# A change to a kernel

A Trainium2 kernel in raw Bass. Each change is traced through the code before it is run; then its result is given, and at the end why.

## The inputs

From the reference program:

~~~python
D_MODEL = 1024
BATCH = 1
SEQ = 256
DEPTH = 1
MEM_LEN = 256
MOBA_HEADS = 8
MOBA_HEAD_DIM = 64
MOBA_BLOCK = 256
MOBA_TOPK = 3
FOX_HEADS = 8
FOX_HEAD_DIM = 64
MEM_HEADS = 4
MEM_HEAD_DIM = 128
Q_BLOCK = 128
ROPE_THETA = 500000.0
ROPE_FRACTION_DIV = 4
N_BRANCHES = 3
D_FF = ((-((-8 * D_MODEL) // 3)) + 255) // 256 * 256
NORM_EPS = 1e-6
MOBA_WIDTH = MOBA_HEADS * MOBA_HEAD_DIM
FOX_WIDTH = FOX_HEADS * FOX_HEAD_DIM
MEM_WIDTH = MEM_HEADS * MEM_HEAD_DIM
IN_SIZES = (MOBA_WIDTH,) * 3 + (FOX_WIDTH,) * 3 + (FOX_HEADS, MEM_WIDTH) + (D_MODEL,) * N_BRANCHES
D_IN = sum(IN_SIZES)
DEPTH_2 = 2
N_MIXERS = 4
N_HEADS = 8
HEAD_DIM = D_MODEL // N_HEADS
ROPE_THETA_2 = 10000.0
HG_CHUNK = 64
DA_HALF = HEAD_DIM // 2
NSA_GROUPS = 2
NSA_HPG = N_HEADS // NSA_GROUPS
CMP_BLOCK = 32
CMP_STRIDE = 16
SLC_BLOCK = 64
SLC_TOPK = 16
WINDOW = 512
NSA_Q_BLOCK = 64
D_FF_2 = 2816
N_EXPERTS = 8
TOP_K = 2
D_FF_EXPERT = 3584
MOE_BLOCK = 128
LN_EPS = 1e-5
NEG = -1e30
FORCE = 1e9
def setup_inputs(seed=0):
    out = dict(first_inputs(seed))
    for name, value in second_inputs(seed + 1).items():
        if name != "x":
            out[name + "_2"] = value
    return out
def setup_inputs(seed=0):
    import zlib
    import numpy as np
    out = dict(_drawn_inputs(seed))
    spreads = {}
    factors = {'g_q_moba': 3.436,
     'g_k_moba': 3.294,
     'g_q_fox': 2.888,
     'g_k_fox': 3.195,
     'g_q_mem': 7.426,
     'g_k_mem': 5.38,
     'g_mem': 3.672,
     'hg_lb_2': 8.0,
     'hg_norm_g_2': 8.0,
     'da_norm_g_2': 8.0}
    for name, (base, spread) in spreads.items():
        noise = np.random.default_rng([zlib.crc32(name.encode()), seed]).standard_normal(out[name].shape)
        drawn = base * np.exp(spread * noise) if base else spread * noise
        out[name] = jnp.asarray(drawn.astype(out[name].dtype))
    for name, factor in factors.items():
        out[name] = (out[name] * factor).astype(out[name].dtype)
    return out
~~~

## The kernel

This version passes the check below. Parts that the changes do not touch are left out, as marked.

~~~python
import math
from contextlib import ExitStack
import numpy as np
import concourse.bass as bass
from concourse import mybir
F32 = mybir.dt.float32
FR = mybir.dt.float32r
U16 = mybir.dt.uint16
BF16 = mybir.dt.bfloat16
ALU = mybir.AluOpType
ACT = mybir.ActivationFunctionType
AX = mybir.AxisListType
D = 1024
S = 256
FF = 2816
FFE = 3584
NE = 8
NEG = -1e30
# ... lines 19 to 28 stand in the diff
C_RM = 384
C_RD = 448
# ... lines 31 to 38 stand in the diff
    r = np.arange(128)
    c[:, C_ID:C_ID + 128] = np.eye(128)
    c[:, C_TRIU:C_TRIU + 128] = r[:, None] <= r[None, :]
    c[:, C_CAUS:C_CAUS + 128] = np.where(r[None, :] > r[:, None], NEG, 0.0)
# ... lines 43 to 46 left out
    pos = np.arange(S, dtype=np.float32)
# ... lines 48 to 51 left out
    for t in range(2):
        a = ang[128 * t:128 * t + 128]
        c[:, C_RM + 32 * t:C_RM + 32 * t + 32] = np.concatenate([np.cos(a), np.cos(a), -np.sin(a), np.sin(a)], 1)
# ... lines 55 to 60 stand in the diff
class Stream:
    def __init__(self, e, own):
        self.e, self.own, self.n, self.seen = e, own, 0, {}
    def wait_ge(self, s, v):
        if v > 0 and self.seen.get(s.name, 0) < v:
            self.seen[s.name] = v
            self.e.wait_ge(s, v)
    def step(self, instruction):
        instruction.then_inc(self.own, 1)
        self.n += 1
        return self.own, self.n
class Banks:
# ... lines 73 to 75 left out
        self.full, self.out, self.last = {}, {}, [None] * 8
    def put(self, name, b, full=None, out=None):
        if full is None:
            self.n_full[b] += 1
            full = (self.s_full[b], self.n_full[b])
        if out is None:
            self.n_out[b] += 1
            out = (self.s_out[b], self.n_out[b])
        self.full[name], self.out[name], self.last[b] = full, out, out
        return full[0]
def build(nc, I, table, out):
    ctx = ExitStack()
    with ctx:
        def sb(name, shape, dt=F32):
            return ctx.enter_context(nc.sbuf_tensor(name, shape, dt))
        ring = sb("ring", [128, NSLOT, 4096])
        H = sb("H", [128, 2, D])
        XH = sb("XH", [128, 8, S], FR)
        XL = sb("XL", [128, 8, S], FR)
        HH, HL = (x[:, :, :].rearrange("p a n -> p (a n)").rearrange("p (t d) -> p t d", t=2) for x in (XH, XL))
        CT = sb("CT", [128, C_KEEP])
        with ExitStack() as part:
            LEVM = part.enter_context(nc.sbuf_tensor("LEVM", [128, 1024], U16))
        PO = sb("PO", [128, 2, CAP], FR)
# ... lines 100 to 107 left out
        LAMB = sb("LAMB", [128, 256])
        BFG = sb("BFG", [128, 8])
        WFG = sb("WFG", [128, 8, 8])
# ... lines 111 to 118 stand in the diff
            AR1 = part.enter_context(nc.sbuf_tensor("AR1", [128, 18 * 1024], F32))
            YH = part.enter_context(nc.sbuf_tensor("YH", [128, 4, S], FR))
            YL = part.enter_context(nc.sbuf_tensor("YL", [128, 4, S], FR))
# ... lines 122 to 124 left out
            AR3 = part.enter_context(nc.sbuf_tensor("AR3", [128, 14 * 1024 + 512], F32))
        with ExitStack() as part:
# ... lines 127 to 135 stand in the diff
                LZ = part2.enter_context(nc.sbuf_tensor("LZ", [128, 2, D], F32))
                LT = part2.enter_context(nc.sbuf_tensor("LT", [128, 4, 512], F32))
            EH = pt("EH", [128, 8, CAP], FR)
            EL = pt("EL", [128, 8, CAP], FR)
# ... lines 140 to 145 stand in the diff
            return ctx.enter_context(nc.semaphore(name))
        s_ring = [sem(f"s_ring{i}") for i in range(NSLOT + 1)]
        s_full = [sem(f"s_full{i}") for i in range(8)]
        s_out = [sem(f"s_out{i}") for i in range(8)]
        s_hi, s_lo, s_used = sem("s_hi"), sem("s_lo"), sem("s_used")
        s_colh, s_cols = sem("s_colh"), sem("s_cols")
        s_ms, s_rs, s_z, s_za = sem("s_ms"), sem("s_rs"), sem("s_z"), sem("s_za")
        s_ssq, s_ss1, s_sq = sem("s_ssq"), sem("s_ss1"), sem("s_sq")
        s_gn, s_rope = sem("s_gn"), sem("s_rope")
        s_tanh, s_mgp, s_mg = sem("s_tanh"), sem("s_mgp"), sem("s_mg")
# ... lines 156 to 162 stand in the diff
        s_gth, s_gg, s_ggp, s_osq, s_od = (sem(n) for n in ("s_gth", "s_gg", "s_ggp", "s_osq", "s_od"))
        s_lam, s_lme, s_rx, s_ru, s_mix, s_dsq, s_doo = (sem(n) for n in ("s_lam", "s_lme", "s_rx", "s_ru", "s_mix", "s_dsq", "s_doo"))
        s_hh, s_hl, s_rt, s_rte, s_mk, s_one, s_most, s_pos, s_gw = (sem(n) for n in ("s_hh", "s_hl", "s_rt", "s_rte", "s_mk", "s_one", "s_most", "s_pos", "s_gw"))
        s_po, s_eh, s_el, s_pot, s_zh, s_zl, s_add, s_h8 = (sem(n) for n in ("s_po", "s_eh", "s_el", "s_pot", "s_zh", "s_zl", "s_add", "s_h8"))
        s_pe, s_act, s_dve, s_pool = sem("s_pe"), sem("s_act"), sem("s_dve"), sem("s_pool")
        o_p2, o_mm, o_mv, o_act, o_dve = sem("o_p2"), sem("o_mm"), sem("o_mv"), sem("o_act"), sem("o_dve")
        o_w = [sem(f"o_w{i}") for i in range(3)]
        banks = Banks(s_full, s_out)
        T = {}
        ident = CT[:, C_ID:C_ID + 128]
        triu = CT[:, C_TRIU:C_TRIU + 128]
# ... lines 174 to 180 stand in the diff
        def cols(name, c0, c1):
# ... lines 182 to 189 stand in the diff
                for c in range(0, n, 512):
                    m = min(512, n - c)
                    ls += [cols(g, c, c + m), cols(u, c, c + m)] + held
                    held = [rows(d, c // 128, (c + m) // 128)]
# ... lines 194 to 204 left out
        WL_E += [cols("da_w_out_2", 0, 512), cols("da_w_out_2", 512, 1024)]
# ... lines 206 to 215 stand in the diff
        SLOT = [i % NSLOT for i in range(N_PRE)]
        for m in range(len(WL_M)):
            SLOT.append(NSLOT if m % 4 == 3 else (N_PRE + m % 4) % NSLOT)
        USE = [SLOT[0:i].count(SLOT[i]) for i in range(len(WL))]
        BEFORE = [max((j for j in range(i) if SLOT[j] == SLOT[i]), default=-1) for i in range(len(WL))]
        PIECES, PLACE, AFTER, LAST_OF = [], [], [], []
# ... lines 222 to 242 left out
        def piece(k):
            i, t0, t1 = PIECES[k]
            n = WL[i][4]
            m = (t1 - t0) * n
            b, at = PLACE[k]
            return slot(i)[:, t0 * n:t1 * n], HIS[b][:, at:at + m], LOS[b][:, at:at + m]
        def slot(i):
            return ring[:, SLOT[i], :] if SLOT[i] < NSLOT else ring4[:, :]
# ... lines 251 to 253 left out
        LEVS = AR1[:, 4096:5120]
        GATE = [ar(AR1, 2048, 2, D), ar(AR1, 0, 2, D), ar(AR1, 0, 2, D)]
        MRG = ar(AR1, 4096, 2, D)
        QT = {n: ar(AR1, 6144 + 1024 * i, 4, S) for i, n in enumerate(("qm", "km", "qf", "kf", "qc", "kc"))}
# ... lines 258 to 289 left out
        for s, at in enumerate([("km", 0), ("km", 2), ("vm", 0), ("vm", 2), ("g20", 0), ("g20", 2)]):
# ... lines 291 to 293 left out
        for s, at in enumerate([("g00", 0), ("g00", 2), ("g01", 0), ("g01", 2), ("b0", 0), ("b0", 2), ("g10", 0), ("g10", 1), ("g10", 2), ("g10", 3)]):
# ... lines 295 to 321 left out
        def pe_program(e):
            pe = Stream(e, s_pe)
            at = [0]
            def room(b):
                if banks.last[b] is not None:
                    pe.wait_ge(*banks.last[b])
            def next_piece(name, key):
                k = at[0]
                at[0] += 1
                i, t0, t1 = PIECES[k]
                assert WL[i][:2] == (name, key), (WL[i][:2], name, key)
                pe.wait_ge(s_lo, k + 1)
                _, hi, lo = piece(k)
                return hi.rearrange("p (t n) -> p t n", t=t1 - t0), lo.rearrange("p (t n) -> p t n", t=t1 - t0), (s_used, k + 1)
            def mm3(o, xh, xl, wh, wl, start, stop):
                e.matmul(o, xh, wh, start=start, stop=False)
                e.matmul(o, xh, wl, start=False, stop=False)
                return e.matmul(o, xl, wh, start=False, stop=stop)
            def turn4(b, src, name, **kw):
                for j in range(3):
                    e.transpose(PS[b][:, 128 * j:128 * j + 128], src[:, 128 * j:128 * j + 128], ident)
                e.transpose(PS[b][:, 384:512], src[:, 384:512], ident).then_inc(banks.put(name, b, **kw), 1)
# ... lines 344 to 726 left out
            for i, n in enumerate(DA_ITEMS):
                c0 = 1024 * ("q", "k", "v").index(n[1]) + 512 * int(n[2])
# ... lines 729 to 737 left out
            room(4)
            pe.wait_ge(s_one, 1)
            pe.wait_ge(s_mk, 1)
# ... lines 741 to 814 stand in the diff
                pe.wait_ge(s_zl, 2 * ex + q + 1)
                pe.wait_ge(s_pot, 2 * ex + 1)
                e.matmul(PS[b][:, :], POT[:, tt, :], ZH[:, cs], start=True, stop=False)
                e.matmul(PS[b][:, :], POT[:, tt, :], ZL[:, cs], start=False, stop=True).then_inc(banks.put(("cb", ex, k), b, out=(s_add, 4 * ex + k + 1)), 1)
            for q in range(2):
                gather(0, q)
# ... lines 821 to 848 stand in the diff
            pe = Stream(e, s_pe)
            def mm(o, l, r, a, b):
                return e.matmul(o, l, r, start=a, stop=b)
            pe.wait_ge(s_add, 4 * NE)
            for ex in range(NE):
                pe.wait_ge(o_p2, ex + 2)
# ... lines 855 to 881 left out
                for k in range(4):
                    tt, cs = k // 2, slice(512 * (k % 2), 512 * (k % 2) + 512)
                    mm(PS[k][:, :], P2T[:, tt, :], ZO[:, cs], True, True).then_inc(o_mm, 1)
                pe.wait_ge(o_mv, 9 * ex + 9)
        def act_program(e):
# ... lines 887 to 900 left out
            def piece_done():
                done[0] += 1
                split_to(done[0] + 3)
# ... lines 904 to 1105 left out
            def pieces_done(n):
                for _ in range(n):
                    piece_done()
# ... lines 1109 to 1232 left out
            for tt in range(2):
# ... lines 1234 to 1237 left out
                e.activation(HH[:, tt, :], H[:, tt, :], ACT.Copy).then_inc(s_hh, 1)
            a.wait_ge(s_rt, 1)
            for tt in range(2):
                e.activation(E2[:, tt:tt + 1], MX8[:, tt, 1:2], ACT.Exp, bias=NM8[:, tt:tt + 1])
            for tt in range(2):
                e.activation(LG8[:, tt, :], LG8[:, tt, :], ACT.Exp, bias=NM8[:, tt:tt + 1]).then_inc(s_rte, 1)
# ... lines 1244 to 1296 stand in the diff
            for tt in range(2):
# ... lines 1298 to 1314 left out
        def dve_program(e):
            v = Stream(e, s_dve)
            at = [0]
            def split_to(k):
                while at[0] <= min(k, NP - 1):
                    n = at[0]
                    at[0] += 1
                    src, hi, lo = piece(n)
# ... lines 1323 to 1325 left out
            def pieces_done(n=1):
                for _ in range(n):
                    done[0] += 1
                    split_to(done[0] + 2)
# ... lines 1330 to 1787 left out
            tri = CT[:, C_TRI8:C_TRI8 + 64].rearrange("p (a b) -> p a b", a=8)
            for tt in range(2):
                oth = LG8[:, tt, :].unsqueeze(1).to_broadcast([128, 8, 8])
                own = LG8[:, tt, :].unsqueeze(2).to_broadcast([128, 8, 8])
# ... lines 1792 to 1798 left out
            e.tensor_scalar(NM8, MX8[:, :, 0], -1.0, None, ALU.mult).then_inc(s_rt, 1)
            t = v.step(e.tensor_reduce(MK, C4, AX.X, ALU.add))
            v.wait_ge(*t)
            e.tensor_scalar(MK, MK, 2.0, None, ALU.is_lt).then_inc(s_mk, 1)
# ... lines 1803 to 1839 stand in the diff
                    v.wait_ge(*banks.full["cb", ex - 1, 3])
                e.tensor_copy(POT[:, :, :], PS[7][:, 0:256].rearrange("p (a n) -> p a n", a=2)).then_inc(s_pot, 1)
                e.tensor_copy(GS[ex], PS[7][:, 256:257]).then_inc(s_pot, 1)
            def down_out(ex):
                v.wait_ge(s_pot, 2 * ex + 2)
                for q in range(2):
# ... lines 1846 to 1852 stand in the diff
                if ex:
                    v.wait_ge(s_add, 4 * (ex - 1) + k + 1)
                e.tensor_tensor(x, x, PS[b][:, :], ALU.add).then_inc(s_add, 1)
# ... lines 1856 to 1860 left out
            v.wait_ge(s_rte, 2)
            t = v.step(e.tensor_scalar(E2, E2, 1.0, None, ALU.add))
            v.wait_ge(*t)
            t = v.step(e.reciprocal(E2, E2))
# ... lines 1865 to 1899 stand in the diff
                v.wait_ge(s_add, 4 * (NE - 1) + k + 1)
# ... lines 1901 to 1907 stand in the diff
            for tt, c in ((0, 0), (0, 1), (1, 0)):
                gain_rows(3, tt, c)
# ... lines 1910 to 1916 stand in the diff
                for tt in range(2):
                    t = e.tensor_scalar(P2[:, tt, :], iota, POS2[:, tt, ex:ex + 1], None, ALU.is_equal)
                t.then_inc(o_p2, 1)
# ... lines 1920 to 1943 left out
        def pool_program(e):
# ... lines 1945 to 2064 left out
            e.memset(ONES_M, 1.0).then_inc(s_one, 1)
# ... lines 2066 to 2068 left out
            inverse_root("ln3")
            gain_rows(3, 1, 1)
# ... lines 2071 to 2093 stand in the diff
        def sp_second(e):
            q = Stream(e, s_pe)
            q.wait_ge(s_add, 4 * NE)
            for ex in range(NE):
                for c in range(7):
                    k = 7 * ex + c
                    for i, (name, n0, n1) in enumerate((("moe_w_gate_2", 512 * c, 0), ("moe_w_up_2", 512 * c, 0), ("moe_w_down_2", 4 * c, 4))):
                        src = I[f"{name}.{ex}"].rearrange("(t p) n -> p t n", p=128)
                        src = src[:, n0:n0 + n1, :] if n1 else src[:, :, n0:n0 + 512]
                        if k:
                            x0, c0 = divmod(k - 1, 7)
# ... lines 2105 to 2119 left out
        QD, KD = ar(AR3, 0, 8, S), ar(AR3, 2048, 8, S)
# ... lines 2121 to 2153 left out
        LP, LS, LE, NL = sm(128), sm(2), sm(2), sm(1)
        DRS = [[sm(2), sm(2)] for _ in range(8)]
        DMX, DNM, DRI = ([[sm(2), sm(2)] for _ in range(4)] for _ in range(3))
        C4 = LP.rearrange("p (t a b) -> p t a b", t=2, a=8)
# ... lines 2158 to 2163 stand in the diff
        XO = LZ[:, 0, :].rearrange("p (k n) -> p k n", k=8)
        ZO = LZ[:, 1, :]
# ... lines 2166 to 2169 left out
        POS2 = HID[:, 1, 8:24].rearrange("p (a n) -> p a n", a=2)
# ... lines 2171 to 2173 left out
        def _(e):
            pe_program(e)
        @block.scalar
        def _(e):
            act_program(e)
        @block.vector
        def _(e):
            dve_program(e)
        @block.gpsimd
        def _(e):
            pool_program(e)
        @block.sync
        def _(e):
# ... lines 2187 to 2197 left out
    arrays, I = {}, {}
# ... lines 2199 to 2202 left out
        elif name in _ROWS:
# ... lines 2204 to 2208 left out
        I[name] = ap
# ... lines 2210 to 2214 left out
    table = nc.dram_tensor("in_table", c.shape, F32, kind="ExternalInput").ap()
# ... lines 2216 to 2219 left out
~~~

## The check

Each version is built for the chip and then run in the instruction-level simulator with its race detector on. The run must end, and the outputs must be finite and agree with the reference within bounds. A version can fail by a data race, a semaphore race, a deadlock, NaN or inf, wrong values, a read of memory that it has not written, or a refusal by the build. The simulator fills memory that was never written with NaN and refuses most reads of bytes that still belong to an earlier tile. The race detector takes semaphore waits and drains, with what follows from them, as order. Queue order serves between TensorE's matmuls and transposes, except in the row-tile case below; on another engine it does not order a compute instruction's write after an earlier compute instruction's read, whatever the distance. It also counts as data races, when nothing orders them, two engines on one PSUM bank and 32-partition quadrant, reads included; two matmuls from different row tiles of one tiling mode into one bank and quadrant; and two Pool instructions in which different Q7 cores both read or both write the same 16 partitions, the cores being counted from each operand's start partition. A wait on an engine's compute instruction covers its earlier compute instructions. Most reads of SBUF or PSUM bytes last written under another tensor's name are refused, padding included.

## Change 1, to the kernel above

~~~diff
--- before.py
+++ after.py
@@ -19,10 +19,13 @@
 ALPHA = 4.0 ** 0.25
 LAM_INIT = 0.8 - 0.6 * math.exp(-0.3)
 NSLOT = 3
-CH = 896
+CH = 512
 NCH = FFE // CH
 CAP = 128
 LIM = 128
+LIM_L = 64
+RANK = (0, 5, 1, 2, 6, 3, 4, 7)
+LIGHT = (1, 4, 7)
 C_ID = 0
 C_TRIU = 128
 C_CAUS = 256
@@ -31,8 +34,9 @@
 C_TRI8 = 704
 C_IOTA = 768
 C_LEV = 896
+C_LAST = 1920
 C_KEEP = C_LEV
-C_END = 1920
+C_END = 2112
 V_MIX, V_MEM, V_FFN, V_LNG, V_LNB, V_QF, V_KF, V_QC, V_KC, V_LB = 0, 8, 16, 24, 56, 88, 89, 90, 91, 92
 def constant_table():
     c = np.zeros((128, C_END), np.float32)
@@ -55,6 +59,8 @@
         a = ang2[128 * t:128 * t + 128]
         c[:, C_RD + 128 * t:C_RD + 128 * t + 128] = np.concatenate([np.cos(a), np.cos(a), -np.sin(a), np.sin(a)], 1)
     c[:, C_IOTA:C_IOTA + 128] = np.where(r < LIM, r, -999)[None, :]
+    c[:, C_LAST:C_LAST + 128] = np.where(r % 64 < LIM_L, r % 64, -999)[None, :]
+    c[:, C_LAST + 128:C_LAST + 192] = r[:, None] % 64 == np.arange(64)[None, :]
     i = np.arange(8)
     c[:, C_TRI8:C_TRI8 + 64] = (i[None, :] < i[:, None]).astype(np.float32).reshape(1, 64)
     return c
@@ -111,8 +117,9 @@
         WRT = sb("WRT", [128, 8, 8])
         W8 = [sb(f"W8{i}", [128, 8, 8], FR) for i in range(4)]
         CNT = sb("CNT", [1, 1], mybir.dt.int32)
+        EID = sb("EID", [1, 8], mybir.dt.int32)
         MH = sb("MH", [128, 8])
-        SM = sb("SM", [128, 1024])
+        SM = sb("SM", [128, 1008])
         WHB = [sb(f"WHB{i}", [128, 2048], FR) for i in range(2)]
         WLB = [sb(f"WLB{i}", [128, 2048], FR) for i in range(2)]
         with ExitStack() as part:
@@ -127,9 +134,10 @@
             def pt(name, shape, dt=F32):
                 return part.enter_context(nc.sbuf_tensor(name, shape, dt))
             HID = pt("HID", [128, 2, CH])
+            UB = pt("UB", [128, CH])
+            SGT = pt("SGT", [128, 256])
             HTH = pt("HTH", [128, 2, 512], FR)
             HTL = pt("HTL", [128, 2, 512], FR)
-            EHT, ELT = (x[:, :, :].rearrange("p a n -> p (a n)") for x in (HTH, HTL))
             WHX = [pt(f"WHX{i}", [128, 2048], FR) for i in range(2)]
             WLX = [pt(f"WLX{i}", [128, 2048], FR) for i in range(2)]
             with ExitStack() as part2:
@@ -140,6 +148,7 @@
             ZH = pt("ZH", [128, D], FR)
             ZL = pt("ZL", [128, D], FR)
             ring4 = pt("ring4", [128, 4096])
+            CT2 = pt("CT2", [128, 192])
         P8 = ctx.enter_context(nc.psum_tensor("PS", [128, 4096], F32))
         PS = [P8[:, 512 * b:512 * b + 512] for b in range(8)]
         def sem(name):
@@ -156,7 +165,8 @@
         s_nm, s_pv, s_yh = sem("s_nm"), sem("s_pv"), sem("s_yh")
         s_const, s_w8, s_sel, s_lga, s_lg, s_levm = (sem(n) for n in ("s_const", "s_w8", "s_sel", "s_lga", "s_lg", "s_levm"))
         s_tab, s_x, s_mem, s_vec, s_bc, s_ln, s_outd, s_lvt, s_pset = (sem(n) for n in ("s_tab", "s_x", "s_mem", "s_vec", "s_bc", "s_ln", "s_outd", "s_lvt", "s_pset"))
-        s_hid, s_hth, s_htl, s_sgt = sem("s_hid"), sem("s_hth"), sem("s_htl"), sem("s_sgt")
+        s_tab2 = sem("s_tab2")
+        s_hid, s_hth, s_htl, s_sgt, s_ub, s_perm = sem("s_hid"), sem("s_hth"), sem("s_htl"), sem("s_sgt"), sem("s_ub"), sem("s_perm")
         s_nb, s_tm, s_hp, s_hd = sem("s_nb"), sem("s_tm"), sem("s_hp"), sem("s_hd")
         s_lbd, s_lbe, s_sg, s_kk, s_lf, s_cc, s_q0, s_set = (sem(n) for n in ("s_lbd", "s_lbe", "s_sg", "s_kk", "s_lf", "s_cc", "s_q0", "s_set"))
         s_ed, s_ee, s_qs, s_ks, s_lv, s_stt, s_vv = (sem(n) for n in ("s_ed", "s_ee", "s_qs", "s_ks", "s_lv", "s_stt", "s_vv"))
@@ -174,7 +184,7 @@
         sm_at = [0]
         def sm(n):
             sm_at[0] += n
-            assert sm_at[0] <= 1024
+            assert sm_at[0] <= 1008
             return SM[:, sm_at[0] - n:sm_at[0]]
         def ar(area, at, a, n):
             return area[:, at:at + a * n].rearrange("p (a n) -> p a n", a=a)
@@ -182,8 +192,6 @@
             return (name, c0, I[name].rearrange("(t p) n -> p t n", p=128)[:, :, c0:c1], 8, c1 - c0)
         def rows(name, t0, t1):
             return (name, t0, I[name].rearrange("(t p) n -> p t n", p=128)[:, t0:t1, :], t1 - t0, D)
-        def half_cols(name, c0, t0):
-            return (name, (c0, t0), I[name].rearrange("(t p) n -> p t n", p=128)[:, t0:t0 + 4, c0:c0 + CH], 4, CH)
         def ffn_list(jobs, n):
             ls, held = [], []
             for g, u, d in jobs:
@@ -206,10 +214,8 @@
         WL_M, held = [], []
         for ex in range(NE):
             for c in range(NCH):
-                for name in (f"moe_w_gate_2.{ex}", f"moe_w_up_2.{ex}"):
-                    WL_M += [half_cols(name, CH * c, 0), half_cols(name, CH * c, 4)]
-                WL_M += held
-                held = [rows(f"moe_w_down_2.{ex}", 7 * c, 7 * c + 4), rows(f"moe_w_down_2.{ex}", 7 * c + 4, 7 * c + 7)]
+                WL_M += [(f"gate {ex}", CH * c, None, 8, CH), (f"up {ex}", CH * c, None, 8, CH)] + held
+                held = [(f"down {ex}", 4 * c, None, 4, D)]
         WL_M += held
         WL = WL_A + WL_F1 + WL_C + WL_F2 + WL_E + WL_M
         N_PRE = len(WL) - len(WL_M)
@@ -741,74 +747,95 @@
             e.matmul(PS[4][:, 0:8], triu, MK[:, 0, :], start=True, stop=True)
             e.matmul(PS[4][:, 8:16], ONES_M, MK[:, 0, :], start=True, stop=False)
             e.matmul(PS[4][:, 8:16], triu, MK[:, 1, :], start=False, stop=True)
-            e.matmul(PS[4][0:1, 16:24], ONES_M[:, 0:1], MK[:, 0, :], start=True, stop=False)
-            e.matmul(PS[4][0:1, 16:24], ONES_M[:, 0:1], MK[:, 1, :], start=False, stop=True).then_inc(banks.put("cnt", 4), 1)
+            e.matmul(PS[4][:, 16:24], ONES_M, MK[:, 0, :], start=True, stop=False)
+            e.matmul(PS[4][:, 16:24], ONES_M, MK[:, 1, :], start=False, stop=True).then_inc(banks.put("cnt", 4), 1)
             def gather(ex, q):
                 pe.wait_ge(s_po, ex + 1)
                 pe.wait_ge(s_hh, 2)
                 pe.wait_ge(s_hl, 2)
+                light = ex in LIGHT
                 for n, src in enumerate((HH, HL)):
-                    b = 6 + n
-                    room(b)
+                    b = 6 + (q if light else n)
+                    if not (light and n):
+                        room(b)
                     for j in range(4):
                         d = 4 * q + j
                         for tt in range(2):
-                            t = e.matmul(PS[b][:, 128 * j:128 * j + CAP], src[:, tt, 128 * d:128 * d + 128], PO[:, tt, :], start=(tt == 0), stop=(tt == 1))
-                    t.then_inc(banks.put(("ga", ex, q, n), b, out=((s_eh, s_el)[n], 2 * ex + q + 1)), 1)
-            def expert_half(kind, name, ex, c, b0):
-                for q in range(4):
-                    hi, lo, used = next_piece(name, (CH * c, 4 * (q // 2)))
-                    pe.wait_ge(s_eh, 2 * ex + q // 2 + 1)
-                    pe.wait_ge(s_el, 2 * ex + q // 2 + 1)
-                    for j in range(2):
-                        kt = 2 * q + j
-                        for s in range(2):
-                            if kt == 0:
-                                room(b0 + s)
-                            cs = slice(448 * s, 448 * s + 448)
-                            t = mm3(PS[b0 + s][:, 0:448], EH[:, kt, :], EL[:, kt, :], hi[:, j, cs], lo[:, j, cs], kt == 0, kt == 7)
+                            if light:
+                                at_ = 128 * j + 64 * n
+                                t = e.matmul(PS[b][:, at_:at_ + 64], src[:, tt, 128 * d:128 * d + 128], PO[:, tt, 0:64], start=(tt == 0), stop=(tt == 1))
+                            else:
+                                t = e.matmul(PS[b][:, 128 * j:128 * j + CAP], src[:, tt, 128 * d:128 * d + 128], PO[:, tt, :], start=(tt == 0), stop=(tt == 1))
+                    if n or not light:
+                        t.then_inc(banks.put(("ga", ex, q, n), b), 1)
+            def expert_half(kind, ex, c, b):
+                for h2 in range(2):
+                    hi, lo, used = next_piece(f"{kind} {ex}", CH * c)
+                    if ex not in LIGHT:
+                        pe.wait_ge(*banks.out["ga", ex, h2, 0])
+                    pe.wait_ge(*banks.out["ga", ex, h2, 1])
+                    if h2 == 0:
+                        room(b)
+                    for j in range(4):
+                        kt = 4 * h2 + j
+                        if ex in LIGHT:
+                            e.matmul(PS[b][:, :], EH[:, kt, :], hi[:, j, :], start=(kt == 0), stop=False)
+                            t = e.matmul(PS[b][:, :], EH[:, kt, :], lo[:, j, :], start=False, stop=(kt == 7))
+                        else:
+                            t = mm3(PS[b][:, :], EH[:, kt, :], EL[:, kt, :], hi[:, j, :], lo[:, j, :], kt == 0, kt == 7)
                     t.then_inc(used[0], 1)
-                for s in range(2):
-                    banks.put((kind, ex, c, s), b0 + s, full=used, out=(s_sgt if kind == "mg" else s_h8, NCH * ex + c + 1))
+                banks.put((kind, ex, c), b, full=used)
                 T["e read", ex] = used
             def expert_turn(ex, c):
-                n = NCH * ex + c
+                i = (NCH * ex + c) % 2
                 room(6)
-                room(7)
-                pe.wait_ge(s_h8, n + 1)
-                for j in range(7):
-                    t = e.transpose(P8[:, 3072 + 128 * j:3200 + 128 * j], HID[:, n % 2, 128 * j:128 * j + 128], ident)
-                t.then_inc(banks.put(("mt", ex, c), 7, out=(s_htl, 24 + n + 1)), 1)
-                banks.put(("mt", ex, c, 6), 6, full=banks.full["mt", ex, c], out=(s_htl, 24 + n + 1))
-            def expert_down(ex, c, between=lambda: None):
-                n = NCH * ex + c
-                for q in range(4):
-                    hi, lo, used = next_piece(f"moe_w_down_2.{ex}", 7 * c + 4 * (q // 2))
-                    pe.wait_ge(s_htl, 24 + n + 1)
-                    if c == 0 and q == 0:
+                if ex in LIGHT:
+                    pe.wait_ge(s_tab2, 16)
+                    for n, (kind, src) in enumerate((("gate", HID[:, i, :]), ("up", UB[:, :]))):
+                        pe.wait_ge(*banks.out[kind, ex, c])
+                        for j in range(4):
+                            at_ = 256 * n + 64 * j
+                            t = e.matmul(PS[6][:, at_:at_ + 64], src[:, 128 * j:128 * j + 128], CT2[:, 128:192], start=True, stop=True)
+                    t.then_inc(banks.put(("mt", ex, c), 6), 1)
+                else:
+                    pe.wait_ge(*banks.out["up", ex, c])
+                    turn4(6, HID[:, i, :], ("mt", ex, c))
+            def expert_down(ex, c, between):
+                i = (NCH * ex + c) % 2
+                for h2 in range(2):
+                    hi, lo, used = next_piece(f"down {ex}", 4 * c)
+                    pe.wait_ge(s_htl, 24 + NCH * ex + c + 1)
+                    if c == 0 and h2 == 0:
                         room(4)
                         room(5)
-                    for jj in range(2 if q < 3 else 1):
-                        j = 2 * q + jj
+                    for jj in range(2):
+                        j = 2 * h2 + jj
                         xs = slice(128 * j, 128 * j + 128)
-                        for s in range(2):
-                            cs = slice(512 * s, 512 * s + 512)
-                            t = mm3(PS[4 + s][:, :], EHT[:, xs], ELT[:, xs], hi[:, jj, cs], lo[:, jj, cs], c == 0 and j == 0, c == NCH - 1 and j == 6)
+                        for q in range(2):
+                            cs = slice(512 * q, 512 * q + 512)
+                            first, end = c == 0 and j == 0, c == NCH - 1 and j == 3
+                            if ex in LIGHT:
+                                e.matmul(PS[4 + q][:, :], HTH[:, i, xs], hi[:, jj, cs], start=first, stop=False)
+                                t = e.matmul(PS[4 + q][:, :], HTH[:, i, xs], lo[:, jj, cs], start=False, stop=end)
+                            else:
+                                t = mm3(PS[4 + q][:, :], HTH[:, i, xs], HTL[:, i, xs], hi[:, jj, cs], lo[:, jj, cs], first, end)
                     t.then_inc(used[0], 1)
-                    if q == 1:
+                    if h2 == 0:
                         between()
+                T["ht read", ex, c, "m"] = used
                 if c == NCH - 1:
-                    for s in range(2):
-                        banks.put(("md", ex, s), 4 + s, full=used, out=(s_zl, 2 * ex + s + 1))
+                    for q in range(2):
+                        banks.put(("md", ex, q), 4 + q, full=used, out=(s_zl, 2 * ex + q + 1))
             def scatter_lists(ex):
                 room(7)
                 pe.wait_ge(s_po, ex + 1)
-                pe.wait_ge(s_gw, 2)
+                pe.wait_ge(s_gw, 3)
                 for tt in range(2):
                     e.transpose(PS[7][:, 128 * tt:128 * tt + 128], PO[:, tt, :].bitcast(F32), ident)
-                e.matmul(PS[7][:, 256:257], PO[:, 0, :].bitcast(F32), G[:, 0, ex:ex + 1], start=True, stop=False)
-                e.matmul(PS[7][:, 256:257], PO[:, 1, :].bitcast(F32), G[:, 1, ex:ex + 1], start=False, stop=True).then_inc(banks.put(("sl", ex), 7, out=(s_pot, 2 * ex + 2)), 1)
-            def combine(ex, k, b):
+                r = RANK[ex]
+                e.matmul(PS[7][:, 256:257], PO[:, 0, :].bitcast(F32), GR[:, 0, r:r + 1], start=True, stop=False)
+                e.matmul(PS[7][:, 256:257], PO[:, 1, :].bitcast(F32), GR[:, 1, r:r + 1], start=False, stop=True).then_inc(banks.put(("sl", ex), 7, out=(s_pot, 2 * ex + 2)), 1)
+            def combine(ex, k, b=7):
                 tt, q = k // 2, k % 2
                 cs = slice(512 * q, 512 * q + 512)
                 room(b)
@@ -821,28 +848,27 @@
             before = None
             for ex in range(NE):
                 for c in range(NCH):
-                    last = c == NCH - 1
-                    expert_half("mg", f"moe_w_gate_2.{ex}", ex, c, 0)
+                    i = (NCH * ex + c) % 2
+                    more = c == NCH - 1 and ex < NE - 1
+                    expert_half("gate", ex, c, i)
                     if before is not None:
                         expert_turn(*before)
-                    if last:
-                        scatter_lists(ex)
-                    expert_half("mu", f"moe_w_up_2.{ex}", ex, c, 2)
-                    if ex and c in (1, 2):
-                        combine(ex - 1, 2 * c - 2, 7)
-                        combine(ex - 1, 2 * c - 1, 6)
-                    more = last and ex < NE - 1
+                    expert_half("up", ex, c, 2 + i)
                     if more:
                         gather(ex + 1, 0)
+                    if ex and 1 <= c <= 4:
+                        combine(ex - 1, c - 1)
+                    if c == 5:
+                        scatter_lists(ex)
                     if before is not None:
                         expert_down(*before, (lambda: gather(ex + 1, 1)) if more else (lambda: None))
                     before = ex, c
             expert_turn(*before)
-            expert_down(*before)
+            expert_down(*before, lambda: None)
             for k in range(4):
                 combine(NE - 1, k, (7, 0, 1, 2)[k])
             pe.wait_ge(s_most, 1)
-            n_most = e.value_load(CNT[0:1, 0:1], min_val=0, max_val=S)
+            n_most = e.value_load(CNT[0:1, 0:1], min_val=0, max_val=S + LIM)
             with e.If(n_most > LIM):
                 pe_second(e)
         def pe_second(e):
@@ -1244,53 +1270,85 @@
             def gathered(ex, q):
                 if ex:
                     a.wait_ge(*T["e read", ex - 1])
-                a.wait_ge(*banks.full["ga", ex, q, 0])
-                e.activation(EH[:, 4 * q:4 * q + 4, :], PS[6][:, :].rearrange("p (j n) -> p j n", j=4), ACT.Copy).then_inc(s_eh, 1)
+                n, b = (1, 6 + q) if ex in LIGHT else (0, 6)
+                a.wait_ge(*banks.full["ga", ex, q, n])
+                e.activation(EH[:, 4 * q:4 * q + 4, :], PS[b].rearrange("p (j n) -> p j n", j=4), ACT.Copy).then_inc(banks.out["ga", ex, q, n][0], 1)
             def expert_gate(ex, c):
                 n = NCH * ex + c
-                a.wait_ge(*banks.full["mg", ex, c, 1])
+                a.wait_ge(*banks.full["gate", ex, c])
                 if n >= 2:
                     a.wait_ge(*banks.full["mt", (n - 2) // NCH, (n - 2) % NCH])
-                if n < 2:
-                    a.wait_ge(s_most, 1)
-                g = P8[:, 0:1024].rearrange("p (s n) -> p s n", s=2)[:, :, 0:448]
-                e.activation(HID[:, n % 2, :].rearrange("p (s n) -> p s n", s=2), g, ACT.Silu).then_inc(s_sgt, 1)
-            def expert_turned(ex, c):
-                a.wait_ge(*banks.full["mt", ex, c])
-                e.activation(EHT[:, 0:CH], P8[:, 3072:3072 + CH], ACT.Copy).then_inc(s_hth, 1)
+                else:
+                    a.wait_ge(*banks.full["cnt"])
+                e.activation(HID[:, n % 2, :], PS[n % 2], ACT.Copy if ex in LIGHT else ACT.Silu).then_inc(banks.out["gate", ex, c][0], 1)
+            def expert_up(ex, c):
+                n = NCH * ex + c
+                if ex in LIGHT:
+                    a.wait_ge(*banks.full["up", ex, c])
+                    a.wait_ge(*banks.full["mt", (n - 1) // NCH, (n - 1) % NCH])
+                    e.activation(UB[:, :], PS[2 + n % 2], ACT.Copy).then_inc(banks.out["up", ex, c][0], 1)
+            def expert_turned(ex, c, stage):
+                n = NCH * ex + c
+                light = ex in LIGHT
+                if stage == 0 and light:
+                    a.wait_ge(*banks.full["mt", ex, c])
+                    if T["light at", n]:
+                        a.wait_ge(s_htl, 24 + T["light at", n])
+                    e.activation(SGT[:, :], PS[6][:, 0:256], ACT.Silu).then_inc(s_sgt, 1)
+                if stage == 1 or not light:
+                    if n >= 2:
+                        a.wait_ge(*T["ht read", (n - 2) // NCH, (n - 2) % NCH, "m"])
+                    if light:
+                        a.wait_ge(s_ub, T["light", n] + 1)
+                        h = HTH[:, n % 2, :].rearrange("p (j x n) -> p j x n", j=4, x=2)[:, :, 0, :]
+                        e.activation(h, SGT[:, :].rearrange("p (j n) -> p j n", j=4), ACT.Copy).then_inc(s_hth, 1)
+                    elif stage == 0:
+                        a.wait_ge(*banks.full["mt", ex, c])
+                        e.activation(HTH[:, n % 2, :], PS[6], ACT.Copy).then_inc(s_hth, 1)
             def down_out(ex):
                 for q in range(2):
                     a.wait_ge(*banks.full["md", ex, q])
                     a.wait_ge(s_pot, 2 * ex + 2)
                     if ex:
                         a.wait_ge(*banks.full["cb", ex - 1, 3])
-                    e.activation(ZH[:, 512 * q:512 * q + 512], PS[4 + q][:, :], ACT.Copy, scale=GS[ex]).then_inc(s_zh, 1)
+                    e.activation(ZH[:, 512 * q:512 * q + 512], PS[4 + q], ACT.Copy, scale=GS[ex]).then_inc(s_zh, 1)
+            k, at_ = 0, 0
+            for n in range(NCH * NE):
+                if n // NCH in LIGHT:
+                    T["light", n], T["light at", n] = k, at_
+                    k, at_ = k + 1, n + 1
             for q in range(2):
                 gathered(0, q)
             before = None
             for ex in range(NE):
                 for c in range(NCH):
-                    pieces_done(4)
+                    piece_done()
                     expert_gate(ex, c)
+                    piece_done()
                     if before is not None:
-                        expert_turned(*before)
-                    pieces_done(4)
+                        expert_turned(*before, 0)
+                    piece_done()
+                    if before is not None:
+                        expert_turned(*before, 1)
+                    piece_done()
+                    expert_up(ex, c)
                     more = c == NCH - 1 and ex < NE - 1
                     if more:
                         gathered(ex + 1, 0)
                     if before is not None:
-                        pieces_done(2)
+                        piece_done()
                         if more:
                             gathered(ex + 1, 1)
-                        pieces_done(2)
+                        piece_done()
                         if before[1] == NCH - 1:
                             down_out(before[0])
                     before = ex, c
-            expert_turned(*before)
-            pieces_done(4)
+            for stage in range(2):
+                expert_turned(*before, stage)
+            pieces_done(2)
             down_out(NE - 1)
             a.wait_ge(s_most, 1)
-            n_most = e.value_load(CNT[0:1, 0:1], min_val=0, max_val=S)
+            n_most = e.value_load(CNT[0:1, 0:1], min_val=0, max_val=S + LIM)
             with e.If(n_most > LIM):
                 act_second(e)
             norm_rows("ln3")
@@ -1803,37 +1861,92 @@
             row_lows(0)
             row_lows(1)
             v.wait_ge(*banks.full["cnt"])
-            t = v.step(e.tensor_reduce(MOST[0:1, :], PS[4][0:1, 16:24], AX.X, ALU.max))
-            v.wait_ge(*t)
-            e.tensor_copy(CNT[:, :], MOST[0:1, :]).then_inc(s_most, 1)
+            e.tensor_copy(CNT0, PS[4][:, 16:24])
+            e.tensor_copy(NCNT, PS[4][:, 16:24]).then_inc(s_one, 1)
             v.wait_ge(s_mk, 1)
             e.tensor_tensor(POS, PS[4][:, 0:16].rearrange("p (a e) -> p a e", a=2), MK, ALU.mult).then_inc(banks.out["cnt"][0], 1)
             v.wait_ge(*banks.out["cnt"])
             e.tensor_scalar(POS, POS, -1.0, None, ALU.add).then_inc(s_pos, 1)
             v.wait_ge(s_pos, 1)
-            iota = CT[:, C_IOTA:C_IOTA + CAP]
             def lists(ex):
                 if ex:
                     v.wait_ge(*banks.full["sl", ex - 1])
-                for tt in range(2):
-                    t = e.tensor_scalar(PO[:, tt, :], iota, POS[:, tt, ex:ex + 1], None, ALU.is_equal)
+                iota = CT2[:, 0:CAP] if ex in LIGHT else CT[:, C_IOTA:C_IOTA + CAP]
+                v.wait_ge(s_tab2, 16)
+                pos = POSR if ex else POS
+                for tt in range(2):
+                    t = e.tensor_scalar(PO[:, tt, :], iota, pos[:, tt, RANK[ex]:RANK[ex] + 1], None, ALU.is_equal)
                 t.then_inc(s_po, 1)
+            def order():
+                v.wait_ge(s_one, 2)
+                t = v.step(e.memset(NCNT[:, 0:1], 999.0))
+                v.wait_ge(*t)
+                oth = NCNT.unsqueeze(1).to_broadcast([128, 8, 8])
+                own = NCNT.unsqueeze(2).to_broadcast([128, 8, 8])
+                v.step(e.tensor_tensor(C4[:, 0], oth, own, ALU.is_gt))
+                t = v.step(e.tensor_tensor(C4[:, 1], oth, own, ALU.is_equal))
+                v.wait_ge(*t)
+                t = v.step(e.tensor_tensor(C4[:, 1], C4[:, 1], tri, ALU.mult))
+                v.wait_ge(*t)
+                t = v.step(e.tensor_tensor(C4[:, 0], C4[:, 0], C4[:, 1], ALU.add))
+                v.wait_ge(*t)
+                t = v.step(e.tensor_reduce(RNK, C4[:, 0], AX.X, ALU.add))
+                v.wait_ge(*t)
+                t = v.step(e.tensor_scalar(CAPV, RNK, 4.5, float(LIM - LIM_L), ALU.is_lt, ALU.mult))
+                eight = CT[:, C_IOTA:C_IOTA + 8]
+                t2 = v.step(e.tensor_tensor(C4[:, 0], RNK.unsqueeze(1).to_broadcast([128, 8, 8]), eight.unsqueeze(2).to_broadcast([128, 8, 8]), ALU.is_equal))
+                v.wait_ge(*t)
+                t = v.step(e.tensor_scalar(CAPV, CAPV, float(LIM_L), None, ALU.add))
+                v.wait_ge(*t2)
+                t2 = v.step(e.tensor_tensor(C4[:, 1], C4[:, 0], eight.unsqueeze(1).to_broadcast([128, 8, 8]), ALU.mult))
+                v.wait_ge(*t2)
+                t2 = v.step(e.tensor_reduce(MX8[:, 0, :], C4[:, 1], AX.X, ALU.add))
+                v.wait_ge(*t2)
+                e.tensor_copy(EID[:, :], MX8[0:1, 0, :]).then_inc(s_perm, 1)
+                v.wait_ge(*t)
+                v.wait_ge(s_rte, 2)
+                for src, dst in ((POS, POSR), (G, GR)):
+                    if src is G:
+                        v.wait_ge(s_gw, 2)
+                    for tt in range(2):
+                        t = v.step(e.tensor_tensor(Q4[:, tt], C4[:, 0], src[:, tt, :].unsqueeze(1).to_broadcast([128, 8, 8]), ALU.mult))
+                    v.wait_ge(*t)
+                    for tt in range(2):
+                        t = e.tensor_reduce(dst[:, tt, :], Q4[:, tt], AX.X, ALU.add)
+                    if src is G:
+                        t.then_inc(s_gw, 1)
+                    else:
+                        v.wait_ge(*v.step(t))
+                t = v.step(e.tensor_tensor(MX8[:, 1, :], CNT0, CAPV, ALU.subtract))
+                v.wait_ge(*t)
+                t = v.step(e.tensor_reduce(MOST, MX8[:, 1, :], AX.X, ALU.max))
+                v.wait_ge(*t)
+                e.tensor_scalar(CNT[:, :], MOST[0:1, :], float(LIM), None, ALU.add).then_inc(s_most, 1)
             def gathered(ex, q):
+                if ex in LIGHT:
+                    return
                 if ex:
                     v.wait_ge(*T["e read", ex - 1])
                 v.wait_ge(*banks.full["ga", ex, q, 1])
-                e.tensor_copy(EL[:, 4 * q:4 * q + 4, :], PS[7][:, :].rearrange("p (j n) -> p j n", j=4)).then_inc(s_el, 1)
+                e.tensor_copy(EL[:, 4 * q:4 * q + 4, :], PS[7].rearrange("p (j n) -> p j n", j=4)).then_inc(banks.out["ga", ex, q, 1][0], 1)
             def expert_turned(ex, c):
                 n = NCH * ex + c
+                if ex in LIGHT:
+                    k = T["light", n]
+                    v.wait_ge(s_sgt, k + 1)
+                    e.tensor_tensor(SGT[:, :], PS[6][:, 256:512], SGT[:, :], ALU.mult).then_inc(s_ub, 1)
+                    v.wait_ge(s_hth, 24 + n + 1)
+                    h = HTH[:, n % 2, :].rearrange("p (j x n) -> p j x n", j=4, x=2)
+                    e.tensor_tensor(h[:, :, 1, :], SGT[:, :].rearrange("p (j n) -> p j n", j=4), h[:, :, 0, :].bitcast(F32), ALU.subtract).then_inc(s_htl, 1)
+                    return
                 v.wait_ge(s_hth, 24 + n + 1)
-                e.tensor_tensor(ELT[:, 0:CH], P8[:, 3072:3072 + CH], EHT[:, 0:CH].bitcast(F32), ALU.subtract).then_inc(s_htl, 1)
+                e.tensor_tensor(HTL[:, n % 2, :], PS[6], HTH[:, n % 2, :].bitcast(F32), ALU.subtract).then_inc(s_htl, 1)
             def expert_up(ex, c):
                 n = NCH * ex + c
-                v.wait_ge(*banks.full["mu", ex, c, 1])
-                v.wait_ge(s_sgt, n + 1)
-                h = HID[:, n % 2, :].rearrange("p (s n) -> p s n", s=2)
-                u = P8[:, 1024:2048].rearrange("p (s n) -> p s n", s=2)[:, :, 0:448]
-                e.tensor_tensor(h, u, h, ALU.mult).then_inc(s_h8, 1)
+                if ex not in LIGHT:
+                    v.wait_ge(*banks.full["up", ex, c])
+                    v.wait_ge(*banks.out["gate", ex, c])
+                    e.tensor_tensor(HID[:, n % 2, :], PS[2 + n % 2], HID[:, n % 2, :], ALU.mult).then_inc(banks.out["up", ex, c][0], 1)
             def scatter_lists(ex):
                 v.wait_ge(*banks.full["sl", ex])
                 if ex:
@@ -1846,7 +1959,7 @@
                     v.wait_ge(s_zh, 2 * ex + q + 1)
                     e.scalar_tensor_tensor(out=ZL[:, 512 * q:512 * q + 512], in0=PS[4 + q][:, :], scalar=GS[ex], in1=ZH[:, 512 * q:512 * q + 512].bitcast(F32),
                                            op0=ALU.mult, op1=ALU.subtract).then_inc(s_zl, 1)
-            def combined(ex, k, b):
+            def combined(ex, k, b=7):
                 tt, q = k // 2, k % 2
                 x = H[:, tt, 512 * q:512 * q + 512]
                 v.wait_ge(*banks.full["cb", ex, k])
@@ -1865,35 +1978,35 @@
             v.wait_ge(*t)
             for tt in range(2):
                 e.scalar_tensor_tensor(out=G[:, tt, :], in0=LG8[:, tt, :], scalar=E2[:, tt:tt + 1], in1=MK[:, tt, :], op0=ALU.mult, op1=ALU.mult).then_inc(s_gw, 1)
+            order()
             before = None
             for ex in range(NE):
                 for c in range(NCH):
-                    last = c == NCH - 1
-                    pieces_done(4)
+                    pieces_done(2)
                     if before is not None:
                         expert_turned(*before)
-                    if last:
+                    pieces_done()
+                    expert_up(ex, c)
+                    pieces_done()
+                    more = c == NCH - 1 and ex < NE - 1
+                    if more:
+                        gathered(ex + 1, 0)
+                    if ex and 1 <= c <= 4:
+                        combined(ex - 1, c - 1)
+                    if c == 5:
                         scatter_lists(ex)
                         if ex < NE - 1:
                             lists(ex + 1)
-                    pieces_done(4)
-                    expert_up(ex, c)
-                    if ex and c in (1, 2):
-                        combined(ex - 1, 2 * c - 2, 7)
-                        combined(ex - 1, 2 * c - 1, 6)
-                    more = last and ex < NE - 1
-                    if more:
-                        gathered(ex + 1, 0)
                     if before is not None:
-                        pieces_done(2)
+                        pieces_done()
                         if more:
                             gathered(ex + 1, 1)
-                        pieces_done(2)
+                        pieces_done()
                         if before[1] == NCH - 1:
                             down_out(before[0])
                     before = ex, c
             expert_turned(*before)
-            pieces_done(4)
+            pieces_done(2)
             down_out(NE - 1)
             for k in range(4):
                 combined(NE - 1, k, (7, 0, 1, 2)[k])
@@ -1901,7 +2014,7 @@
                 v.step(e.bn_stats(LNS[3][k // 2][:, 6 * (k % 2):6 * (k % 2) + 6], H[:, k // 2, 512 * (k % 2):512 * (k % 2) + 512]))
             v.wait_ge(s_dve, v.n)
             v.wait_ge(s_most, 1)
-            n_most = e.value_load(CNT[0:1, 0:1], min_val=0, max_val=S)
+            n_most = e.value_load(CNT[0:1, 0:1], min_val=0, max_val=S + LIM)
             with e.If(n_most > LIM):
                 dve_second(e)
             norm_rows(3)
@@ -1910,7 +2023,7 @@
         def dve_second(e):
             v = Stream(e, s_dve)
             iota = CT[:, C_IOTA:C_IOTA + CAP]
-            e.tensor_scalar(POS2, POS, float(-LIM), None, ALU.add).then_inc(o_p2, 1)
+            e.tensor_tensor(POS2, POS, CAPV.unsqueeze(1).to_broadcast([128, 2, 8]), ALU.subtract).then_inc(o_p2, 1)
             v.wait_ge(o_p2, 1)
             for ex in range(NE):
                 v.wait_ge(o_mm, 33 * ex)
@@ -2071,23 +2184,36 @@
             p.wait_ge(s_outd, 32)
         def sp_program(e):
             q = Stream(e, s_pe)
+            def source(i):
+                if WL[i][2] is not None:
+                    return WL[i][2]
+                kind, ex = WL[i][0].split()
+                ex, at_ = int(ex), WL[i][1]
+                w = I[f"moe_w_{kind}_2"]
+                if ex and (kind, at_) == ("gate", 0):
+                    q.wait_ge(s_perm, 1)
+                    T["expert", ex] = e.value_load(EID[0:1, RANK[ex]:RANK[ex] + 1], min_val=0, max_val=NE - 1)
+                w = w[bass.ds(T["expert", ex], 1)] if ex else w[0:1]
+                w = w.rearrange("o (t p) n -> p (o t) n", p=128)
+                return w[:, at_:at_ + 4, :] if kind == "down" else w[:, :, at_:at_ + CH]
             def load(i):
                 t, n = WL[i][3:]
                 if BEFORE[i] >= 0:
                     q.wait_ge(s_lo, LAST_OF[BEFORE[i]] + 1)
                 elif SLOT[i] == NSLOT:
                     q.wait_ge(s_used, FIRST["E"])
-                e.dma_start(slot(i)[:, 0:t * n].rearrange("p (t n) -> p t n", t=t), WL[i][2]).then_inc(s_ring[SLOT[i]], 16)
+                    e.dma_start(CT2[:, :], table[:, C_LAST:C_END]).then_inc(s_tab2, 16)
+                e.dma_start(slot(i)[:, 0:t * n].rearrange("p (t n) -> p t n", t=t), source(i)).then_inc(s_ring[SLOT[i]], 16)
             load(0)
             e.dma_start(H[:, :, :], I["x"].rearrange("(a p) n -> p a n", p=128)).then_inc(s_x, 16)
             load(1)
             load(2)
-            e.dma_start(LEVS, table[:, C_KEEP:C_END]).then_inc(s_lvt, 16)
+            e.dma_start(LEVS, table[:, C_KEEP:C_LAST]).then_inc(s_lvt, 16)
             for i in range(NSLOT, len(WL)):
                 load(i)
             q.wait_ge(s_most, 1)
             q.wait_ge(s_lo, NP)
-            n_most = e.value_load(CNT[0:1, 0:1], min_val=0, max_val=S)
+            n_most = e.value_load(CNT[0:1, 0:1], min_val=0, max_val=S + LIM)
             with e.If(n_most > LIM):
                 sp_second(e)
             q.wait_ge(s_outd, 32)
@@ -2158,6 +2284,8 @@
         Q4 = VS[:, 0:128].rearrange("p (t a b) -> p t a b", t=2, a=8)
         LG8, MX8, G, MK, POS = (sm(16).rearrange("p (a e) -> p a e", a=2) for _ in range(5))
         NM8, E2, MOST = sm(2), sm(2), sm(1)
+        NCNT, CNT0, RNK, CAPV = sm(8), sm(8), sm(8), sm(8)
+        POSR, GR = (sm(16).rearrange("p (a e) -> p a e", a=2) for _ in range(2))
         GS = [sm(1) for _ in range(NE)]
         WARM = sm(8)
         ONES_M = HID[:, 0, 0:128]
~~~

### Trace

1. Hunks in order.
 - Constants: `CH` 896 to 512 (so `NCH` = 7), `LIM_L`, `RANK`, `LIGHT = (1, 4, 7)`, and table columns 1920 to 2112.
 - SBUF: `EID`, `UB`, `SGT` and `CT2` added, `SM` cut to 1008, `EHT`/`ELT` dropped.
 - Semaphores: `s_tab2`, `s_ub`, `s_perm`.
 - Weight list: `gate`, `up` and `down` entries with source None.
 - TensorE: counts broadcast to all partitions; gather, halves, turn, down, lists and combine use banks 0-3, 4/5, 6 and 7.
 - ScalarE: `gathered`, `expert_gate`, `expert_up`, `expert_turned` in stages, and the loop.
 - VectorE: counts, `order()`, lists, turned, up, and the loop.
 - SP: `source(i)` with a register expert index, and the `CT2` load.
 - Small tiles: `NCNT`, `CNT0`, `RNK`, `CAPV`, `POSR`, `GR`.

2. Space. `HID` goes from 2·896·4 = 7168 bytes to 4096. `UB` is 2048 and `SGT` 1024, so the three total 7168 and `HTH` keeps its offset. `CT2` adds 768 bytes. The `SM` total needs allocations that are left out, so it cannot be formed.

3. Weight pieces. Each load is 8·512 or 4·1024 = 4096 columns and `WHB` holds 2048, which fits two pieces per load. `expert_half` and `expert_down` take two each, with keys `CH * c` and `4 * c` matching `WL_M`. Order: gate, up, then the held down. The TensorE loop consumes gate, up, down of `before`, which is the same order. This closes.

4. Does `s_one` become ambiguous? The Pool memset of `ONES_M` raises it to 1. VectorE raises it to 2 at `NCNT`, after `v.wait_ge(*banks.full["cnt"])`. TensorE's `pe.wait_ge(s_one, 1)` precedes the count matmuls, so only the Pool increment can meet it. `order()` waits for 2. Closed.

5. `order()`. `C4` and `Q4` reuse is separated by step waits. `MX8[:, 0, :]` is overwritten while ScalarE could still read `MX8[:, tt, 1:2]`. The call stands after `v.wait_ge(s_rte, 2)` in the main body, and those ScalarE reads come earlier than the second `s_rte` increment, which the wait covers. `s_gw` gets 2 from `G` and one more from `GR`; `scatter_lists` waits for 3. Closed.

6. `HID` against `ONES_M` (`HID[:, 0, 0:128]`). Gate 0 writes `HID[:, 0, :]` after `a.wait_ge(*banks.full["cnt"])`, whose increment is on the last matmul that reads `ONES_M`. That wait replaces `s_most` and covers the read.

7. SP and `s_perm`. The wait stands at the gate load of expert 1, after the loads of expert 0 up to `up 0` at c = 6. `order()` runs before the VectorE expert loop and needs none of those later loads. No cycle here. `CT2` is loaded at the first load with slot 3, m = 3, which stands behind pieces of phase E being split and used. Closed as far as the printed lines go.

8. Bank 6: who frees each occupant? `put` without `out` does `self.n_out[b] += 1` and `out = (self.s_out[b], self.n_out[b])`, then stores it in `last[b]`. So every such `put` owes exactly one increment of `s_out[6]`. Call the count before the experts A.
 - `gather(0, 0)`, heavy, n = 0: out A+1. ScalarE pays it with `then_inc(banks.out["ga", ex, q, n][0], 1)`.
 - `gather(0, 1)`: `room(6)` waits A+1; its own out is A+2, paid the same way.
 - ex 0, c 0: gate on bank 0, up on bank 2; `before` is None.
 - ex 0, c 1: gate on bank 1, then `expert_turn(0, 0)`. `room(6)` waits A+2, which arrives. Expert 0 is not light, so `turn4(6, HID[:, i, :], ("mt", ex, c))` runs with no `out`, and `banks.put` records (`s_out[6]`, A+3).

9. Is A+3 ever paid? The consumers of ("mt", 0, 0) are ScalarE's `e.activation(HTH[:, n % 2, :], PS[6], ACT.Copy).then_inc(s_hth, 1)` and VectorE's `e.tensor_tensor(HTL[:, n % 2, :], PS[6], ...).then_inc(s_htl, 1)`. They raise `s_hth` and `s_htl`, not `s_out[6]`. The removed version passed `out=(s_htl, 24 + n + 1)`, so its `room` waited on a semaphore that VectorE does raise; that argument is gone. The light branch has the same shape: `banks.put(("mt", ex, c), 6)` without `out`, with readers raising `s_sgt` and `s_ub`.

10. Could another instruction raise `s_out[6]`? In this phase `banks.out[...][0]` is used for "ga", "gate", "up" and "cnt". "gate" lies on banks 0/1, "up" on 2/3, "cnt" on 4. Of the "ga" puts on bank 6, the next is in `gather(1, 0)` at c = 6 of expert 0 (light, b = 6 + 0), later in TensorE's order. No printed instruction raises `s_out[6]` to A+3.

11. The next `room(6)`: ex 0, c 2, `expert_turn(0, 1)`. `banks.last[6]` is (`s_out[6]`, A+3), and `Stream.wait_ge` has seen only A+2, so a real wait is emitted. TensorE stops there. ScalarE then waits for `banks.full["mt", 0, 1]` in its turned stage, VectorE for `s_hth` at 26, and SP for further pieces to be split. `s_out[6]` never moves, so nothing can release TensorE.

12. Remaining places. "sl" on bank 7 carries `out=(s_pot, 2 * ex + 2)`, paid by the two `s_pot` increments. "cb" carries `s_add`, and "md" carries `s_zl`. The "gate" and "up" outs are paid by ScalarE and VectorE, with light "up" paid by ScalarE. Heavy "ga" on bank 7 is paid by VectorE's `gathered`, and light "ga" by ScalarE on bank 6 + q. Only "mt" is unpaid.

13. Weighing. The unpaid release of bank 6 is met on every schedule, at the third chunk of the first expert. No earlier data race was found in the traced lines. A build refusal from `SM` or the register-indexed DMA stays possible but has no printed support. The forecast is a hang: TensorE waits on `s_out[6]` for an increment that no printed instruction makes.

Verdict before the run: it deadlocks (chance of passing: 5 in 100).

### Result

The version deadlocked.

~~~text
DeadlockException: Deadlock detected!
simulate(): machine quiescent with 9 timeline(s) still parked — deadlock:
  Core 0: PE waits for ACT, ACT waits for PE.
  The program has branches, so an instruction said to be still to come may never run.
  Core 0: PE is stuck at I-5511 (EventSemaphore, just before kernel.py:348): s_out6 (Sem118) is 30 and must be >= 31. ACT I-13699 (Activation, kernel.py:1275) would add 1, but comes 48 instructions after I-13620, where ACT is stuck; 10 more instructions would add to it.
  Core 0: ACT is stuck at I-13620 (Activation, kernel.py:1307): s_full6 (Sem110) is 57 and must be >= 58. PE I-5515 (Matmult, kernel.py:349) would add 1, but comes 4 instructions after I-5511, where PE is stuck; 65 more instructions would add to it.
  Core 0: DVE is stuck at I-16695 (TensorTensor, kernel.py:1943): s_hth (Sem157) is 25 and must be >= 26. ACT I-13620 (Activation, kernel.py:1307) would add 1, but ACT is stuck at it; 54 more instructions would add to it.
  Core 0: PL is stuck at I-18361 (TensorTensor, kernel.py:2061): s_ms (Sem125) is 22 and must be >= 23. DVE I-18133 (TensorScalarPtr, kernel.py:1391) would add 1, but comes 809 instructions after I-16695, where DVE is stuck.
  Core 0: SP is stuck at I-18541 (DMACopy, kernel.py:2206): s_lo (Sem121) is 239 and must be >= 240. DVE I-16697 (TensorTensor, kernel.py:1382) would 
~~~

## Trying a fix

Steps 8 to 11 found it. The unpaid put of ("mt", 0, 0) is the release that PE awaits before kernel.py:348: `s_out6` is 30, needs 31. ACT therefore lacks `s_full6` 58, DVE `s_hth` 26 and SP `s_lo` 240. Both `mt` branches need a paid release; `s_htl` follows both readers.

~~~diff
--- before.py
+++ after.py
@@ -797,8 +797,8 @@
                             at_ = 256 * n + 64 * j
                             t = e.matmul(PS[6][:, at_:at_ + 64], src[:, 128 * j:128 * j + 128], CT2[:, 128:192], start=True, stop=True)
-                    t.then_inc(banks.put(("mt", ex, c), 6), 1)
+                    t.then_inc(banks.put(("mt", ex, c), 6, out=(s_htl, 24 + NCH * ex + c + 1)), 1)
                 else:
                     pe.wait_ge(*banks.out["up", ex, c])
-                    turn4(6, HID[:, i, :], ("mt", ex, c))
+                    turn4(6, HID[:, i, :], ("mt", ex, c), out=(s_htl, 24 + NCH * ex + c + 1))
             def expert_down(ex, c, between):
                 i = (NCH * ex + c) % 2
~~~

Each chunk raises `s_htl` once, heavy or light, after ScalarE and VectorE have read bank 6, and the explicit `out` leaves the `s_out[6]` count to `gather`. A light chunk's release needs ScalarE's stage 1, hence the first half of `up`, which TensorE issues before any later `room(6)`, so no cycle appears. Light experts, the register-indexed loads and the values have not yet run, and may hide a second fault. Passing is likelier than not. Chance of passing: 77 in 100.

The patched version passed the check.

The run confirms that the check passes with both `mt` releases paid by `s_htl`; the patched version was not run on a chip. The patch cures the fault: it gives both `mt` puts back the kind of release that the change had dropped, and leaves the rest of the change. No run tested the light hunk alone. There `s_ub` already follows the last read of bank 6, so `s_htl` asks for more than the bank needs. The forecast's "needs ScalarE's stage 1, hence the first half of `up`" rests on the left-out `split_to`.

## Why change 1 failed

The rule comes from the code of `Banks.put`: every `put` without `out` counts one more increment of that bank's `s_out`, and a later wait for that count needs the increment to be made. Before the change, the explicit `out=(s_htl, 24 + n + 1)` on both "mt" puts protected these lines, since VectorE raises that value after ScalarE and VectorE have read the bank. A chip would hang too: the Trainium skill on debugging hangs names unsatisfiable semaphore waits as a cause.

The trace in hindsight. The forecast before the run was right, and steps 8, 9 and 11 decided it.

Step 10 is false: "No printed instruction raises `s_out[6]` to A+3". ScalarE's `gathered(1, 0)` would, as I-13699, but it stands behind the blocked I-13620. Step 13 repeats this: "an increment that no printed instruction makes".

Step 7 is false on the last load before gate of expert 1: "up to `up 0` at c = 6". The list adds `held` after it, so the last is `down 0` with key 20. Its "pieces of phase E being split and used" rests on left-out lines; the printed wait for `FIRST["E"]` is for the pieces before phase E.

Step 2's "`HTH` keeps its offset" is shown only relative to the start of `HID`. Ahead of `HID`, `EID` adds 32 bytes and `SM` loses 64, so the absolute offset does not follow from the printed sizes.

The build-refusal doubt of step 13 is settled: the program reached the simulator, and the patched version passed.

To carry over. When a bank's `put` takes the default release and a later wait counts on it, check that an increment of that bank's `s_out`, ordered after every read of that tile, is made for it. A later tile's increment is no substitute: it belongs to that tile's own release, and here it also sits behind the blocked wait.
